# A change to a kernel

A Trainium2 kernel in raw Bass. Each change is traced through the code before it is run; then its result is given, and at the end why.

## The inputs

From the reference program:

~~~python
D_MODEL = 1024
BATCH = 1
SEQ = 1024
DEPTH = 1
HEAD_DIM = 64
H_GROUP = D_MODEL // 128
W_GROUP = H_GROUP * HEAD_DIM
N_GROUPS = 3
D_MIX = N_GROUPS * W_GROUP
D_IN = N_GROUPS * 4 * W_GROUP + H_GROUP
CHUNK = 64
N_LEFT_CHUNKS = 8
BAND = (N_LEFT_CHUNKS + 1) * CHUNK
REL_CLIP = 128
Q_BLOCK = 128
EPS = 1e-6
kernel_name = "hymba_style_sb_chunk_fox_hybrid"
_drawn_inputs = setup_inputs
def setup_inputs(seed: int = 0) -> dict:
    key = jax.random.key(seed)
    ks = jax.random.split(key, 10)
    f32 = jnp.float32
    x = jax.random.normal(ks[0], (BATCH, SEQ, D_MODEL), f32)
    norm_g = 1.0 + 0.02 * jax.random.normal(ks[1], (DEPTH, D_MODEL), f32)
    w_in = jax.random.normal(ks[2], (DEPTH, D_MODEL, D_IN), f32) * D_MODEL ** -0.5
    b_forget = 3.0 + 0.5 * jax.random.normal(ks[3], (DEPTH, H_GROUP), f32)
    q_norm_ch = 1.0 + 0.02 * jax.random.normal(ks[4], (DEPTH, HEAD_DIM), f32)
    k_norm_ch = 1.0 + 0.02 * jax.random.normal(ks[5], (DEPTH, HEAD_DIM), f32)
    q_norm_fox = 1.0 + 0.02 * jax.random.normal(ks[6], (DEPTH, HEAD_DIM), f32)
    k_norm_fox = 1.0 + 0.02 * jax.random.normal(ks[7], (DEPTH, HEAD_DIM), f32)
    rel_bias = 0.5 * jax.random.normal(ks[8], (DEPTH, H_GROUP, 2 * REL_CLIP + 1), f32)
    w_out = jax.random.normal(ks[9], (DEPTH, D_MIX, D_MODEL), f32) * D_MIX ** -0.5
    return {"x": x, "norm_g": norm_g, "w_in": w_in, "b_forget": b_forget,
            "q_norm_ch": q_norm_ch, "k_norm_ch": k_norm_ch,
            "q_norm_fox": q_norm_fox, "k_norm_fox": k_norm_fox,
            "rel_bias": rel_bias, "w_out": w_out}
def setup_inputs(seed=0):
    import zlib
    import numpy as np
    out = dict(_drawn_inputs(seed))
    spreads = {}
    factors = {'norm_g': 6.671,
     'q_norm_ch': 8.0,
     'k_norm_ch': 8.0,
     'q_norm_fox': 8.0,
     'k_norm_fox': 8.0,
     'rel_bias': 3.834}
    for name, (base, spread) in spreads.items():
        noise = np.random.default_rng([zlib.crc32(name.encode()), seed]).standard_normal(out[name].shape)
        drawn = base * np.exp(spread * noise) if base else spread * noise
        out[name] = __import__('jax').numpy.asarray(drawn.astype(out[name].dtype))
    for name, factor in factors.items():
        out[name] = (out[name] * factor).astype(out[name].dtype)
    return out
~~~

## The kernel

This version passes the check below. Parts that the changes do not touch are left out, as marked.

~~~python
from contextlib import ExitStack
import numpy as np
import concourse.bass as bass
from concourse import mybir
F32 = mybir.dt.float32
F32R = mybir.dt.float32r
ALU = mybir.AluOpType
ACT = mybir.ActivationFunctionType
AX = mybir.AxisListType
P = 128
SEQ = 1024
DM = 1024
HD = 64
HG = 8
WG = HG * HD
NGROUP = 3
DMIX = NGROUP * WG
RELW = 257
CHUNK = 64
WIN = 5
EPS = 1e-6
BIG_NEG = -1e30
# ... lines 23 to 28 stand in the diff
HALF = 512
RING = 3
REVW = P * WIN + P
def group(n):
    return n // (2 * TT * PPG)
# ... lines 34 to 38 left out
def score_parts(n):
    k0, nb = window(n)
    w = nb * P
    if w <= HALF:
        return 0, [(0, k0 * P, max(w, 256))]
    off = 256 if w == 640 else 0
    return off, [(off, k0 * P, HALF - off), (HALF, k0 * P + HALF - off, w + off - HALF)]
def chunks(n):
    nb = window(n)[1]
    return [(c, min(4, nb - c)) for c in range(0, nb, 4)]
# ... lines 49 to 109 stand in the diff
            steps += item
            if n < NB and j + 1 < PAIRS:
                t, k = divmod(done, KT)
                k1 = min(KT, k + UNIT0[r] + (i + 1) * UNITS[r] // len(items) - done)
                rest -= 1
                if k1 > k and rest < 0:
                    steps += [("project", j + 1, t, k, k1)] + ([("raw", j + 1, t)] if k1 == KT else [])
# ... lines 117 to 130 stand in the diff
def turns_of(step):
    if step[0] == "x":
        return 2
    if step[0] == "heads":
        return 1
    if step[0] == "turn":
        return 1
# ... lines 138 to 144 stand in the diff
for _s in PLAN:
    TURN0[_s], HI0[_s] = _t, _h
    _t += turns_of(_s)
    _h += turns_of(_s) if _s[0] != "fold" else 0
VGATE = {s[1:]: i for i, s in enumerate(s for s in PLAN if s[0] == "vgate")}
NORM = {s[1:]: i for i, s in enumerate(s for s in PLAN if s[0] == "norm")}
NORM_A = 2 * PPG
def wchunk(step):
    if step[0] == "weights":
        return step[1] * KT + step[2]
    return PAIRS * KT + 2 * step[2]
def build(nc, x, norm_g, w_in, b_forget, q_norm_ch, k_norm_ch, q_norm_fox, k_norm_fox, rel_bias, w_out, out):
    decay_d = nc.dram_tensor("decay_scratch", (HG, SEQ), F32).ap()
# ... lines 158 to 163 stand in the diff
        def sem(name):
            return ctx.enter_context(nc.semaphore(name))
        big = sb("big", [P, 2 * MT * DM], F32R)
        hT = [big[:, i * KT * SEQ:(i + 1) * KT * SEQ].rearrange("p (k s) -> p k s", k=KT) for i in range(2)]
        w0 = 2 * KT * SEQ
        wpair = [big[:, w0 + i * KT * HALF:w0 + (i + 1) * KT * HALF].rearrange("p (k c) -> p k c", k=KT)
                 for i in range(2)]
        wo = [big[:, i * MT * DM:(i + 1) * MT * DM].rearrange("p (k c) -> p k c", k=MT) for i in range(2)]
        wraw = sb("wraw", [P, 3, HALF])
        raw = sb("raw", [P, TT, HALF])
        stack = sb("stack", [P, 2, 3, SEQ], F32R)
        vst = sb("vst", [P, 2, TT, P], F32R)
        qks = sb("qks", [P, 2, TT, 2, HD])
        gate = sb("gate", [P, 2, TT, HD])
        zbuf = sb("zbuf", [P, 2, SEQ])
        rbuf = sb("rbuf", [P, 2, SEQ + 1])
        bias = sb("bias", [P, 2, SEQ])
        pt = sb("pt", [P, RING, 4, 2, P], F32R)
        mo = sb("mo", [P, 2, TT, HD])
        ident = sb("ident", [P, P])
        identr = sb("identr", [P, P], F32R)
        foldm = sb("foldm", [P, HD])
        mask = sb("mask", [P, 386], F32R)
        ocopy = sb("ocopy", [P, P])
# ... lines 188 to 194 stand in the diff
        bf = sb("bf", [HG, 1])
        psS = ctx.enter_context(nc.psum_tensor("psS", [P, 2, 2 * HALF], F32))
# ... lines 197 to 208 stand in the diff
        s_xn = sem("s_xn")
        s_wld = [sem(f"s_wld{i}") for i in range(3)]
        s_whi = sem("s_whi")
        s_wlo = sem("s_wlo")
        s_turn = sem("s_turn")
        s_hi = sem("s_hi")
        s_evac = sem("s_evac")
        s_proj = sem("s_proj")
        s_wk = sem("s_wk")
        s_raw = sem("s_raw")
# ... lines 219 to 222 left out
        s_qn = sem("s_qn")
        s_vhi = sem("s_vhi")
        s_vlo = sem("s_vlo")
        s_ge = sem("s_ge")
        s_gate = sem("s_gate")
        s_scores = sem("s_scores")
        s_sig = sem("s_sig")
        s_rem = sem("s_rem")
        s_w = sem("s_w")
# ... lines 232 to 238 left out
        s_mo = [sem(f"s_mo{i}") for i in range(4)]
# ... lines 240 to 242 left out
        s_fd = sem("s_fd")
        s_fa = sem("s_fa")
        s_sp = sem("s_sp")
        s_wf = sem("s_wf")
        s_scr = sem("s_scr")
# ... lines 248 to 265 stand in the diff
            return raw[:, 4 * u:4 * u + 4, (4 * s + f) * HD:(4 * s + f + 1) * HD]
        def nslot(n):
            a = 2 * TT * PPG
            return min(n, a), max(0, n - a)
        def last_turn(step):
            return TURN0[step] + turns_of(step)
        def turned(n):
            return last_turn(("turn", n, len(chunks(n)) - 1))
        def bias_loads(n):
            return n // (2 * TT) - PPG + 1
# ... lines 276 to 294 stand in the diff
                    g, jj = divmod(j, PPG)
                    src = w_in[0, k * P:(k + 1) * P, g * 4 * WG:(g + 1) * 4 * WG].rearrange(
                        "p (f c) -> p f c", f=4)[:, :, jj * P:(jj + 1) * P]
                    dst = wraw[:, c % 3, :].rearrange("p (f c) -> p f c", f=4)
                elif c < PAIRS * KT + 2 * MT:
                    k, i = divmod(c - PAIRS * KT, 2)
                    src = w_out[0, k * P:(k + 1) * P, i * HALF:(i + 1) * HALF]
                    dst = wraw[:, c % 3, :]
                else:
                    return
# ... lines 305 to 316 stand in the diff
                    sp.dma_start(gain[HD:P, t + 1:t + 2], k.rearrange("a d -> d a")).then_inc(s_gain, 16)
                sp.dma_start(bf[:, :], b_forget.rearrange("a h -> h a")).then_inc(s_gain, 16)
# ... lines 319 to 328 stand in the diff
                if step[0] == "forget":
                    sp.wait_ge(s_scr, 16)
                    for h in range(HG):
                        sp.dma_start(skew_d[h], rev_d[h:h + 1, :].broadcast_to([P, REVW])).then_inc(s_skew, 16)
                    sp.wait_ge(s_fd, 4)
                    sp.dma_start(decay_d, f_rows[0]).then_inc(s_scr, 16)
# ... lines 335 to 337 left out
                if step[0] == "heads" and step[1] >= PPG and step[3] == 0:
                    _, j, s, _ = step
# ... lines 340 to 342 left out
                    if j > PPG:
                        sp.wait_ge(s_z, nslot((j - 1) * 2 * TT + (s + 1) * TT)[1])
                    head = 2 * (j % PPG) + s
                    if j // PPG == 1:
                        src = bass.AP(skew_d[head].tensor, head * P * REVW + P - 1, [[REVW - 1, P], [1, P * WIN]])
                        sp.dma_start(bias[:, s, 0:P * WIN], src).then_inc(s_bias[s], 16)
                    else:
                        sp.dma_start(bias[:, s, :], decay_d[head:head + 1, :].broadcast_to([P, SEQ])
                                     ).then_inc(s_bias[s], 16)
                if step[0] == "fold" and step[1] % 4 == 3:
                    n = step[1]
                    h, u = n // TT, n % TT // 4
                    sp.wait_ge(s_evac, last_turn(step))
# ... lines 356 to 371 stand in the diff
            nc.gpsimd.memset(foldm[:, :], 0.0).then_inc(s_const, 1)
            nc.gpsimd.memset(bias[:, 0, 0:386], 0.0).then_inc(s_const, 1)
            nc.gpsimd.memset(mhalf[:, :], -0.5).then_inc(s_const, 1)
            nc.gpsimd.memset(rbuf[:, :, SEQ:SEQ + 1], 1.0).then_inc(s_const, 1)
# ... lines 376 to 378 left out
            nc.gpsimd.affine_select(out=foldm[:, :], in_=foldm[:, :], compare_op=ALU.not_equal, fill=0.5,
                                    base=0, pattern=[[-1, HD]], channel_multiplier=1).then_inc(s_const, 1)
            nc.gpsimd.affine_select(out=bias[:, 0, 0:386], in_=bias[:, 0, 0:386], compare_op=ALU.is_gt, fill=BIG_NEG,
                                    base=129, pattern=[[-1, 386]], channel_multiplier=1).then_inc(s_const, 1)
            pool.wait_ge(s_const, 8)
            nc.gpsimd.affine_select(out=foldm[:, :], in_=foldm[:, :], compare_op=ALU.not_equal, fill=0.5,
                                    base=-HD, pattern=[[-1, HD]], channel_multiplier=1).then_inc(s_const, 1)
            for step in PLAN:
# ... lines 387 to 393 stand in the diff
                    pool.wait_ge(s_ss, 2 * (j - PPG) + u + 1)
                    nc.gpsimd.tensor_tensor(rs[:, 16 * u:16 * u + 16], ms[:, 16 * u:16 * u + 16], mhalf[:, 0:16],
                                            ALU.pow).then_inc(s_rs, 1)
                if step[0] == "norm" and step[1] < PPG:
                    _, j, u = step
                    pool.wait_ge(s_raw, TT * j + 4 * u + 4)
                    if j:
                        pool.wait_ge(s_turn, last_turn(("heads", j - 1, 1, u)))
                    nc.gpsimd.tensor_copy(
                        qks[:, :, 4 * u:4 * u + 4, :, :].rearrange("p s t f c -> p t s (f c)"),
                        raw[:, 4 * u:4 * u + 4, :].rearrange("p t (s c) -> p t s c", s=2)[:, :, :, 0:P]).then_inc(s_qc, 1)
                    pool.wait_ge(s_qc, NORM[j, u] + 1)
                if step[0] == "vgate" and step[1] // PPG == 1 and step[3] == 0:
                    _, j, s, u = step
# ... lines 408 to 414 left out
        def _(act):
            act.wait_ge(s_const, 9)
            nc.scalar.activation(identr[:, :], ident[:, :], ACT.Copy).then_inc(s_const, 1)
            nc.scalar.activation(mask[:, :], bias[:, 0, 0:386], ACT.Copy).then_inc(s_const, 1)
            for step in PLAN:
# ... lines 420 to 432 stand in the diff
                        m = TURN0[step] + u
                        act.wait_ge(s_turn, m + 1)
                        nc.scalar.activation(hT[0][:, 4 * u:4 * u + 4, t * P:(t + 1) * P],
                                             psT[:, m % 2, :].rearrange("p (k q) -> p k q", k=4),
                                             ACT.Copy).then_inc(s_hi, 1)
                if kind == "forget":
                    act.wait_ge(s_wf, 16)
                    nc.scalar.activation(wf_hl[0], wf_raw, ACT.Copy).then_inc(s_fa, 1)
                    act.wait_ge(s_fd, 3)
# ... lines 442 to 446 left out
                if kind in ("weights", "wout"):
                    for i in range(1 if kind == "weights" else 2):
                        c = wchunk(step) + i
                        if kind == "weights":
                            dst = by_head(wpair[0][:, step[2], :])
                            src = wraw[:, c % 3, :].rearrange("p (f h c) -> p f h c", f=4, h=2)
                            if step[1]:
                                act.wait_ge(s_wk, KT * (step[1] - 1) + step[2] + 1)
                        else:
                            dst = wo[0][:, step[2], i * HALF:(i + 1) * HALF]
# ... lines 457 to 462 stand in the diff
                    _, j, t = step
                    i = j * TT + t
                    if t < TT - 1:
                        act.wait_ge(s_proj, j * (TT - 1) + t + 1)
                    else:
                        act.wait_ge(s_wk, KT * (j + 1))
                    if t % 4 == 0 and j:
                        act.wait_ge(s_vlo, VGATE[j - 1, 1, t // 4] + 1)
                        act.wait_ge(s_gate, VGATE[j - 1, 1, t // 4] + 1)
                        norms = NORM[j - 1, t // 4] + 1
                        if j <= PPG:
# ... lines 474 to 481 stand in the diff
                    act.wait_ge(s_turn, last_turn(("heads", j - 1, 1, u)))
                    act.wait_ge(s_raw, TT * j + 4 * u + 4)
                    nc.scalar.activation(qks[:, :, 4 * u:4 * u + 4, :, :].rearrange("p s t f c -> p t s (f c)"),
                                         raw[:, 4 * u:4 * u + 4, :].rearrange("p t (s c) -> p t s c", s=2)[:, :, :, 0:P],
                                         ACT.Square).then_inc(s_sq, 1)
                if kind == "heads":
                    _, j, s, u = step
                    g = j // PPG
                    m = TURN0[step]
                    cols = slice(u * HALF, (u + 1) * HALF)
# ... lines 492 to 497 left out
                    nc.scalar.activation(stack[0:HD, s, 0, cols], psT[0:HD, m % 2, :], ACT.Copy,
                                         scale=gain[0:HD, g:g + 1])
# ... lines 500 to 533 left out
                if kind == "values":
                    n = step[1]
                    act.wait_ge(s_pv, CHUNK0[n + 1])
                    nc.scalar.activation(ocopy[:, :], psO[:, 0:P], ACT.Copy).then_inc(s_oc, 1)
                if kind == "turn":
                    _, n, u = step
# ... lines 540 to 542 left out
                    if ci >= RING:
                        act.wait_ge(s_pv, ci - RING + 1)
                    act.wait_ge(s_turn, m + 1)
                    nc.scalar.activation(pt[:, ci % RING, 0:nb, 0, :],
# ... lines 547 to 583 stand in the diff
                        m = TURN0[step] + u
                        dve.wait_ge(s_hi, HI0[step] + u + 1)
                        ks, q = slice(4 * u, 4 * u + 4), slice(t * P, (t + 1) * P)
                        nc.vector.tensor_tensor(hT[1][:, ks, q], psT[:, m % 2, :].rearrange("p (k q) -> p k q", k=4),
                                                hT[0][:, ks, q].bitcast(F32), ALU.subtract).then_inc(s_evac, 1)
                if kind == "forget":
                    dve.wait_ge(s_fa, 1)
                    nc.vector.tensor_tensor(wf_hl[1], wf_raw, wf_hl[0].bitcast(F32), ALU.subtract).then_inc(s_fd, 1)
                    dve.wait_ge(s_f, 1)
                    nc.vector.tensor_scalar(f_rows[1], psS[0:HG, 0, :], bf[:, 0:1], -1.0, ALU.add,
                                            ALU.mult).then_inc(s_fd, 1)
# ... lines 595 to 705 left out
                if kind == "fold":
# ... lines 707 to 719 left out
                    dve.wait_ge(s_turn, m + 1)
                    src = psT[:, m % 2, 0:HD]
                    if group(n):
                        nc.vector.scalar_tensor_tensor(out=mo[:, s, b, :], in0=src, scalar=small[:, n % 4, 3:4],
                                                       in1=gate[:, s, b, :], op0=ALU.mult,
                                                       op1=ALU.mult).then_inc(s_evac, 1)
# ... lines 726 to 748 stand in the diff
            for step in PLAN:
                kind = step[0]
                if kind == "x":
                    t = step[1]
                    pe.wait_ge(s_xn, t + 1)
                    for u in range(2):
                        m = TURN0[step] + u
                        if m >= 2:
# ... lines 757 to 763 stand in the diff
                    pe.wait_ge(s_evac, 2 * TT)
                    for u in range(2):
                        for i, (a, b) in enumerate(((0, 0), (0, 1), (1, 0))):
                            for k in range(KT):
                                ins = nc.tensor.matmul(psS[0:HG, 0, u * HALF:(u + 1) * HALF], wf_hl[a][:, k, :],
                                                       hT[b][:, k, u * HALF:(u + 1) * HALF],
                                                       start=(i == 0 and k == 0), stop=(i == 2 and k == KT - 1))
                    ins.then_inc(s_f, 1)
                if kind == "project":
                    _, j, t, k0, k1 = step
# ... lines 774 to 844 left out
                if kind == "turn":
                    _, n, u = step
# ... lines 847 to 851 left out
                    else:
                        pe.wait_ge(s_w, a)
                    pe.wait_ge(s_evac, m - 1)
                    for i in range(nb):
                        ins = nc.tensor.transpose(psT[:, m % 2, i * P:(i + 1) * P],
                                                  zbuf[:, n % 2, (c + i) * P:(c + i + 1) * P], ident[:, :])
                    ins.then_inc(s_turn, 1)
                if kind == "fold":
                    n = step[1]
                    m = TURN0[step]
                    pe.wait_ge(s_os, n + 1)
                    pe.wait_ge(s_evac, m - 1)
# ... lines 864 to 893 stand in the diff
    import numpy as _np
    import concourse.bacc as _bacc
    from concourse import mybir as _mybir
    from concourse.bass_utils import run_bass_kernel_spmd as _run
    nc = _bacc.Bacc("TRN2", target_bir_lowering=False, num_devices=1)
    arrays, args = {}, []
    for name in _INS:
        a = _np.ascontiguousarray(inputs[name])
        arrays[f"in_{name}_dram"] = a
        args.append(nc.dram_tensor(f"in_{name}_dram", a.shape, _mybir.dt.from_np(a.dtype), kind="ExternalInput").ap())
    args.append(nc.dram_tensor("out_0_dram", (1, SEQ, DM), _mybir.dt.float32, kind="ExternalOutput").ap())
# ... lines 905 to 907 left out
~~~

## The check

Each version is built for the chip and then run in the instruction-level simulator with its race detector on. The run must end, and the outputs must be finite and agree with the reference within bounds. A version can fail by a data race, a semaphore race, a deadlock, NaN or inf, wrong values, a read of memory that it has not written, or a refusal by the build. The simulator fills memory that was never written with NaN and refuses most reads of bytes that still belong to an earlier tile.

## Change 1, to the kernel above

~~~diff
--- before.py
+++ after.py
@@ -23,6 +23,7 @@
 KT = DM // P
 TT = SEQ // P
 MT = DMIX // P
+MF = 8
 PAIRS = NGROUP * HG // 2
 PPG = HG // 2
 NB = PAIRS * 2 * TT
@@ -49,61 +50,74 @@
 CHUNK0 = [0]
 for _n in range(NB):
     CHUNK0.append(CHUNK0[-1] + len(chunks(_n)))
+HEADS_AT = {(0, 1): 1, (1, 0): 3, (1, 1): 5}
+VGATE_AT = {(1, 0): 1, (0, 1): 1, (1, 1): 4}
+NORM_AT = 0
+AHEAD = {"stats": 9, "norm": 10, "heads": 11, "vgate": 11}
 def extras(j, r):
     found = []
-    if r == 0:
-        if j:
-            found.append([("norm", j, 1)])
-        if j + 1 < PAIRS:
-            found.append([("weights", j + 1, KT - 2), ("weights", j + 1, KT - 1)])
-    if r == 1:
-        found += [[("vgate", j, 1, 0)], [("heads", j, 0, 1)], [("vgate", j, 0, 1)]]
-    if r == 3:
-        found.append([("heads", j, 1, 0)])
-    if r == 4:
-        found.append([("vgate", j, 1, 1)])
-    if r == 5:
-        found.append([("heads", j, 1, 1)])
+    if r == NORM_AT and j:
+        found.append([("norm", j, 1)])
+    if r == 0 and j + 1 < PAIRS:
+        found.append([("weights", j + 1, KT - 2), ("weights", j + 1, KT - 1)])
+    found += [[("vgate", j, s, u)] for (s, u), at in VGATE_AT.items() if at == r]
+    found += [[("heads", j, s, u)] for (s, u), at in HEADS_AT.items() if at == r]
     if j + 1 < PAIRS:
-        if r in (9, 15) and j + 1 >= PPG:
+        if r in (AHEAD["stats"], 15) and j + 1 >= PPG:
             found.append([("stats", j + 1, r // 15)])
-        if r == 10:
-            found.append([("norm", j + 1, 0)])
-        if r == 11:
-            found += [[("heads", j + 1, 0, 0)], [("vgate", j + 1, 0, 0)]]
+        for kind in ("norm", "heads", "vgate"):
+            if r == AHEAD[kind]:
+                found.append([(kind, j + 1, 0) if kind == "norm" else (kind, j + 1, 0, 0)])
     if 13 <= r and j + 2 < PAIRS:
         found.append([("weights", j + 2, k) for k in (2 * (r - 13), 2 * (r - 13) + 1)])
-    if r < MT and j + 1 == PAIRS:
-        found.append([("wout", 0, r)])
+    if j + 2 == PAIRS and r == 15:
+        found.append([("wout", 0, 0), ("wout", 0, 1)])
+    if j + 1 == PAIRS and r < 4:
+        found.append([("wout", 0, 2 * r + 2), ("wout", 0, 2 * r + 3)])
+    if j + 1 == PAIRS and r == 1:
+        found.append([("mixed", 0, 0, 0), ("mixed", 0, 0, 1)])
     return found
 def plan():
-    steps = [("square", 0), ("square", 1)]
+    steps = [("square", 0), ("scale", 0), ("square", 1)]
     for t in range(TT):
         steps.append(("x", t))
+        if t == 2:
+            steps.append(("constants",))
+        if t < 4:
+            steps += [("weights", 0, 2 * t), ("weights", 0, 2 * t + 1)]
+        if t + 1 < TT:
+            steps.append(("scale", t + 1))
         if t + 2 < TT:
             steps.append(("square", t + 2))
-        if t < 4:
-            steps += [("weights", 0, 2 * t), ("weights", 0, 2 * t + 1)]
-        if t >= 4:
+        if 1 <= t <= 4:
+            steps.append(("project", 0, 0, 2 * t - 2, 2 * t))
+            if t == 4:
+                steps.append(("raw", 0, 0))
+        elif t > 4:
             steps += [("project", 0, t - 4, 0, KT), ("raw", 0, t - 4)]
     for t in range(4, TT):
+        if t == 4:
+            steps.append(("norm", 0, 0))
         steps += [("project", 0, t, 0, KT), ("raw", 0, t)]
-    steps += [("norm", 0, 0), ("norm", 0, 1), ("heads", 0, 0, 0), ("vgate", 0, 0, 0)]
+        if t == 5:
+            steps.append(("forget", 0))
+        if t == 6:
+            steps += [("heads", 0, 0, 0), ("vgate", 0, 0, 0)]
+    steps.append(("norm", 0, 1))
     steps += [("weights", 1, k) for k in range(KT - 2)]
-    steps.append(("forget", 0))
     for n in range(NB + 3):
         j, r = divmod(n, 2 * TT)
-        items = []
+        kinds = {"S": [], "F": [], "V": [], "T": [], "X": []}
         if n < NB:
-            items.append([("scores", n)])
+            kinds["S"] = [[("scores", n)]]
+            kinds["X"] = extras(j, r)
         if n >= 3:
-            items.append([("fold", n - 3)])
+            kinds["F"] = [[("fold", n - 3)]]
         if 2 <= n < NB + 2:
-            items.append([("values", n - 2)])
+            kinds["V"] = [[("values", n - 2)]]
         if 1 <= n < NB + 1:
-            items += [[("turn", n - 1, u)] for u in range(len(chunks(n - 1)))]
-        if n < NB:
-            items += extras(j, r)
+            kinds["T"] = [[("turn", n - 1, u)] for u in range(len(chunks(n - 1)))]
+        items = [item for kind in ORDER for item in kinds[kind]]
         if r == 0:
             done = rest = 0
         for i, item in enumerate(items):
@@ -117,14 +131,38 @@
                     done += k1 - k
                     if k1 == KT:
                         rest = REST
-    steps.append(("mixed", 0))
+            if n < NB and j + 1 == PAIRS:
+                rest -= 1
+                until = OUT_UNIT0[r] + (i + 1) * OUT_UNITS[r] // len(items)
+                while done < until and rest < 0:
+                    i2, k = divmod(done, MF)
+                    k1 = min(MF, k + until - done)
+                    steps.append(("first", i2, k, k1))
+                    for mark, u in ((4, 0), (10, 1)):
+                        at = 2 * MF * (i2 // 2) + mark
+                        if done < at <= done + k1 - k and i2 // 2 + 1 < TT:
+                            steps.append(("mixed", 0, i2 // 2 + 1, u))
+                    done += k1 - k
+                    if k1 == MF:
+                        steps.append(("part", i2))
+                        rest = REST
+    while done < 2 * TT * MF:
+        i2, k = divmod(done, MF)
+        steps += [("first", i2, k, MF), ("part", i2)]
+        done += MF - k
+    steps += [("wout", 0, MT - 2), ("wout", 0, MT - 1), ("mixed", 1, 0, 0)]
     for t in range(TT):
         if t + 1 < TT:
-            steps.append(("mixed", t + 1))
+            steps.append(("mixed", 1, t + 1, 0))
         steps.append(("out", t))
     return steps
 UNITS = [4, 4, 5, 5, 5, 4, 4, 3, 5, 5, 5, 4, 4, 4, 3, 0]
 REST = 1
+OUT_UNITS = [0, 0, 8, 8, 9, 9, 9, 9, 9, 9, 9, 9, 10, 10, 10, 10]
+OUT_UNIT0 = [sum(OUT_UNITS[:r]) for r in range(2 * TT + 1)]
+assert OUT_UNIT0[-1] == 2 * TT * MF
+XB = 6
+ORDER = "SFVTX"
 UNIT0 = [sum(UNITS[:r]) for r in range(2 * TT + 1)]
 assert UNIT0[-1] == KT * TT
 PLAN = plan()
@@ -138,7 +176,7 @@
     if step[0] == "fold":
         return 1
     if step[0] == "mixed":
-        return MT // 4
+        return 1
     return 0
 TURN0, HI0 = {}, {}
 _t = _h = 0
@@ -158,6 +196,7 @@
     rev_d = nc.dram_tensor("bias_scratch", (HG, REVW), F32).ap()
     skew_d = nc.dram_tensor("skew_scratch", (HG, P, REVW), F32).ap()
     mix_d = nc.dram_tensor("mixed_scratch", (SEQ, DMIX), F32).ap()
+    part_d = nc.dram_tensor("part_scratch", (SEQ, DM), F32).ap()
     with ExitStack() as ctx:
         def sb(name, shape, dt=F32):
             return ctx.enter_context(nc.sbuf_tensor(name, shape, dt))
@@ -188,7 +227,7 @@
         osum = sb("osum", [P, 2, P])
         gain = sb("gain", [P, NGROUP])
         small = sb("small", [P, 4, 4])
-        xs = sb("xs", [P, 2, 2])
+        xs = sb("xs", [P, 4, 2])
         ms = sb("ms", [P, 32])
         rs = sb("rs", [P, 32])
         mhalf = sb("mhalf", [P, 32])
@@ -197,12 +236,18 @@
         psT = ctx.enter_context(nc.psum_tensor("psT", [P, 2, HALF], F32))
         psO = ctx.enter_context(nc.psum_tensor("psO", [P, HALF], F32))
         psP = ctx.enter_context(nc.psum_tensor("psP", [P, HALF], F32))
-        mixin = raw[:, :, :].rearrange("p a b -> p (a b)")
-        mixT = [[stack[:, i, :, :].rearrange("p a b -> p (a b)")[:, q * DMIX:(q + 1) * DMIX] for q in range(2)]
-                for i in range(2)]
+        mixF = [rbuf[:, i, 0:MF * P] for i in range(2)]
+        mixFT = [[big[:, (i * MT + MT - 2) * DM + q * MF * P:(i * MT + MT - 2) * DM + (q + 1) * MF * P]
+                  for i in range(2)] for q in range(2)]
+        piece = [raw[:, i, :] for i in range(4)]
+        mixL = [qks[:, :, :, :, :].rearrange("p s t f c -> p (s t f c)"), zbuf[:, :, :].rearrange("p a b -> p (a b)")]
+        mixLT = [[stack[:, 0, i, q * HALF:(q + 1) * HALF] for i in range(2)] for q in range(2)]
+        total = [raw[:, 4:6, :].rearrange("p a b -> p (a b)"), raw[:, 6:8, :].rearrange("p a b -> p (a b)"),
+                 rbuf[:, 0, 0:SEQ], rbuf[:, 1, 0:SEQ]]
         s_const = sem("s_const")
+        s_gx = sem("s_gx")
         s_gain = sem("s_gain")
-        s_x = [sem(f"s_x{i}") for i in range(4)]
+        s_x = [sem(f"s_x{i}") for i in range(XB)]
         s_xsq = sem("s_xsq")
         s_ms = sem("s_ms")
         s_rs = sem("s_rs")
@@ -248,18 +293,25 @@
         s_skew = sem("s_skew")
         s_rev = sem("s_rev")
         s_revd = sem("s_revd")
-        s_out = [sem("s_out0"), sem("s_out1")]
-        s_mx = [sem("s_mx0"), sem("s_mx1")]
+        s_mxf = [sem("s_mxf0"), sem("s_mxf1")]
+        s_xr = [sem(f"s_xr{i}") for i in range(4)]
+        s_first = sem("s_first")
+        s_half = sem("s_half")
+        s_part = [sem(f"s_part{i}") for i in range(4)]
+        s_mxl = [sem("s_mxl0"), sem("s_mxl1")]
+        s_tot = [sem(f"s_tot{i}") for i in range(4)]
         s_oacc = sem("s_oacc")
         s_res = sem("s_res")
-        s_xr = [sem("s_xr0"), sem("s_xr1")]
+        s_out = [sem(f"s_out{i}") for i in range(4)]
         wf_raw = ocopy[:, 0:KT * HG].rearrange("p (k c) -> p k c", k=KT)
         wf_hl = [pt[:, 0, i, 0, 0:KT * HG].rearrange("p (k c) -> p k c", k=KT) for i in range(2)]
         f_rows = [bias[0:HG, 0, :], bias[0:HG, 1, :], rbuf[0:HG, 0, 0:SEQ], rbuf[0:HG, 1, 0:SEQ]]
         rel_row = osum[0:HG, :, :].rearrange("p a b -> p (a b)")
         rev_row = mo[0:HG, :, :, :].rearrange("p a b c -> p (a b c)")[:, 0:REVW]
         gx = bias[:, 1, :]
-        xt = [raw[:, 2 * i:2 * i + 2, :].rearrange("p a b -> p (a b)") for i in range(4)]
+        xt = [zbuf[:, 0, :], zbuf[:, 1, :], qks[:, 0, :, :, :].rearrange("p t f c -> p (t f c)"),
+              qks[:, 1, :, :, :].rearrange("p t f c -> p (t f c)"), gate[:, :, :, :].rearrange("p s t c -> p (s t c)"),
+              rbuf[:, 1, 0:SEQ]]
         def by_head(w):
             return w.rearrange("p (h f c) -> p f h c", h=2, f=4)
         def part(f, s, u):
@@ -276,19 +328,25 @@
         block = ctx.enter_context(nc.Block())
         @block.sync
         def _(sp):
-            def load_mixed(t):
+            def load_first(t):
                 if t % 4 == 0:
-                    sp.wait_ge(s_mo[t // 2], 16 * PAIRS)
-                    sp.wait_ge(s_mo[t // 2 + 1], 16 * PAIRS)
+                    sp.wait_ge(s_mo[t // 2], 16 * MF)
+                    sp.wait_ge(s_mo[t // 2 + 1], 16 * MF)
                 if t >= 2:
-                    sp.wait_ge(s_turn, last_turn(("mixed", t - 2)))
-                sp.dma_start(mixin[:, (t % 2) * DMIX:(t % 2 + 1) * DMIX],
-                             mix_d[t * P:(t + 1) * P, :]).then_inc(s_mx[t % 2], 16)
-                if t < 2:
-                    sp.wait_ge(s_turn, turned(NB - 2 + t))
-                else:
-                    sp.wait_ge(s_res, t - 1)
-                sp.dma_start(zbuf[:, t % 2, :], x[0, t * P:(t + 1) * P, :]).then_inc(s_xr[t % 2], 16)
+                    sp.wait_ge(s_turn, last_turn(("mixed", 0, t - 2, 1)))
+                sp.dma_start(mixF[t % 2], mix_d[t * P:(t + 1) * P, 0:MF * P]).then_inc(s_mxf[t % 2], 16)
+            def load_residual(i):
+                t, c = divmod(i, 2)
+                if i >= 4:
+                    sp.wait_ge(s_part[i % 4], 16 * (i // 4))
+                sp.dma_start(piece[i % 4], x[0, t * P:(t + 1) * P, c * HALF:(c + 1) * HALF]).then_inc(s_xr[i % 4], 16)
+            def load_last(u):
+                sp.wait_ge(s_mo[2 * u], 16 * PAIRS)
+                sp.wait_ge(s_mo[2 * u + 1], 16 * PAIRS)
+                src = mix_d[u * HALF:(u + 1) * HALF, MF * P:DMIX].rearrange("(t p) c -> p t c", p=P)
+                sp.dma_start(mixL[u].rearrange("p (t c) -> p t c", t=4), src).then_inc(s_mxl[u], 16)
+            def load_total(t):
+                sp.dma_start(total[t % 4], part_d[t * P:(t + 1) * P, :]).then_inc(s_tot[t % 4], 16)
             def load_weights(c):
                 if c < PAIRS * KT:
                     j, k = divmod(c, KT)
@@ -305,12 +363,15 @@
                 if c >= 3:
                     sp.wait_ge(s_wlo, c - 2)
                 sp.dma_start(dst, src).then_inc(s_wld[c % 3], 16)
-            sp.dma_start(xt[0], x[0, 0:P, :]).then_inc(s_x[0], 16)
-            sp.dma_start(gx, norm_g[0:1, :].broadcast_to([P, DM])).then_inc(s_gain, 16)
-            for t in range(1, 4):
-                sp.dma_start(xt[t], x[0, t * P:(t + 1) * P, :]).then_inc(s_x[t], 16)
-            for c in range(3):
-                load_weights(c)
+            def load_x(t):
+                sp.dma_start(xt[t % XB], x[0, t * P:(t + 1) * P, :]).then_inc(s_x[t % XB], 16)
+            load_x(0)
+            sp.dma_start(gx, norm_g[0:1, :].broadcast_to([P, DM])).then_inc(s_gx, 16)
+            load_weights(0)
+            load_weights(1)
+            load_x(1)
+            load_weights(2)
+            load_x(2)
             with nc.allow_non_contiguous_dma(reason="the gains, once"):
                 for t, (q, k) in enumerate(((q_norm_ch, k_norm_ch), (q_norm_fox, k_norm_fox))):
                     sp.dma_start(gain[0:HD, t + 1:t + 2], q.rearrange("a d -> d a")).then_inc(s_gain, 16)
@@ -319,10 +380,11 @@
             sp.dma_start(wf_raw, w_in[0, :, NGROUP * 4 * WG:].rearrange("(k p) c -> p k c", p=P)).then_inc(s_wf, 16)
             sp.dma_start(rel_row, rel_bias[0, :, 1:RELW]).then_inc(s_rev, 16)
             for step in PLAN:
-                if step[0] == "x" and step[1] + 4 < TT:
-                    t = step[1] + 4
-                    sp.wait_ge(s_turn, 2 * (t - 3))
-                    sp.dma_start(xt[t % 4], x[0, t * P:(t + 1) * P, :]).then_inc(s_x[t % 4], 16)
+                if step[0] == "x" and step[1] + 3 < TT:
+                    t = step[1] + 3
+                    if t >= XB:
+                        sp.wait_ge(s_turn, 2 * (t - XB + 1))
+                    load_x(t)
                 if step == ("x", 4):
                     sp.wait_ge(s_revd, 2)
                     sp.dma_start(rev_d, rev_row).then_inc(s_scr, 16)
@@ -356,16 +418,51 @@
                     sp.dma_start(mix_d[u * HALF:(u + 1) * HALF, h * HD:(h + 1) * HD].rearrange("(t p) c -> p t c", p=P),
                                  mo[:, slot(n), 4 * u:4 * u + 4, :]).then_inc(s_mo[2 * u + slot(n)], 16)
                     if n == NB - 5:
-                        for t in range(2):
-                            load_mixed(t)
+                        sp.wait_ge(s_turn, last_turn(("heads", PAIRS - 1, 1, 1)))
+                        load_last(0)
+                    if n == NB - 1:
+                        sp.wait_ge(s_turn, turned(n))
+                        load_last(1)
+                if step == ("mixed", 0, 0, 0):
+                    sp.wait_ge(s_w, 2 * TT * PPG)
+                    load_first(0)
+                    load_first(1)
+                    for k in ((s_vlo, VGATE[PAIRS - 1, 1, 0] + 1), (s_gate, VGATE[PAIRS - 1, 1, 0] + 1),
+                              (s_qn, NORM[PAIRS - 1, 0] - NORM_A + 1)):
+                        sp.wait_ge(*k)
+                    for i in range(4):
+                        load_residual(i)
+                if step[0] == "mixed" and step[1] == 0 and step[3] == 1 and step[2] + 2 < TT:
+                    load_first(step[2] + 2)
+                if step[0] == "part":
+                    i = step[1]
+                    t, c = divmod(i, 2)
+                    sp.wait_ge(s_half, i + 1)
+                    sp.dma_start(part_d[t * P:(t + 1) * P, c * HALF:(c + 1) * HALF],
+                                 piece[i % 4]).then_inc(s_part[i % 4], 16)
+                    if 1 <= i and i + 3 < 2 * TT:
+                        load_residual(i + 3)
+                    if i in (2 * TT - 5, 2 * TT - 1):
+                        if i == 2 * TT - 5:
+                            sp.wait_ge(s_vlo, VGATE[PAIRS - 1, 1, 1] + 1)
+                            sp.wait_ge(s_gate, VGATE[PAIRS - 1, 1, 1] + 1)
+                            sp.wait_ge(s_qn, NORM[PAIRS - 1, 1] - NORM_A + 1)
+                        else:
+                            sp.wait_ge(s_turn, last_turn(("mixed", 0, TT - 1, 1)))
+                        for q in range(4):
+                            sp.wait_ge(s_part[q], 16 * (2 if i == 2 * TT - 5 else 4))
+                        u = 0 if i == 2 * TT - 5 else 2
+                        load_total(u)
+                        load_total(u + 1)
                 if step[0] == "out":
                     t = step[1]
-                    if t + 2 < TT:
-                        load_mixed(t + 2)
                     sp.wait_ge(s_res, t + 1)
-                    sp.dma_start(out[0, t * P:(t + 1) * P, :], rbuf[:, t % 2, 0:SEQ]).then_inc(s_out[t % 2], 16)
+                    sp.dma_start(out[0, t * P:(t + 1) * P, :], total[t % 4]).then_inc(s_out[t % 4], 16)
+                    if t >= 1 and t + 3 < TT:
+                        sp.wait_ge(s_out[(t - 1) % 4], 16)
+                        load_total(t + 3)
             for o in s_out:
-                sp.wait_ge(o, 16 * (TT // 2))
+                sp.wait_ge(o, 16 * (TT // 4))
         @block.gpsimd
         def _(pool):
             nc.gpsimd.memset(ident[:, :], 0.0).then_inc(s_const, 1)
@@ -387,7 +484,7 @@
                 if step[0] == "square":
                     t = step[1]
                     pool.wait_ge(s_ms, t + 1)
-                    nc.gpsimd.tensor_tensor(xs[:, t % 2, 1:2], xs[:, t % 2, 0:1], mhalf[:, 0:1],
+                    nc.gpsimd.tensor_tensor(xs[:, t % 4, 1:2], xs[:, t % 4, 0:1], mhalf[:, 0:1],
                                             ALU.pow).then_inc(s_rs, 1)
                 if step[0] == "stats":
                     _, j, u = step
@@ -420,13 +517,13 @@
                 kind = step[0]
                 if kind == "square":
                     t = step[1]
-                    act.wait_ge(s_x[t % 4], 16 * (t // 4 + 1))
+                    act.wait_ge(s_x[t % XB], 16 * (t // XB + 1))
                     if t:
                         act.wait_ge(s_xsq, t)
-                    if t >= 2:
-                        act.wait_ge(s_xn, t - 1)
-                    nc.scalar.activation(rbuf[:, 0, 0:SEQ], xt[t % 4], ACT.Square,
-                                         accum_out=xs[:, t % 2, 0:1]).then_inc(s_xsq, 1)
+                    if t >= 4:
+                        act.wait_ge(s_xn, t - 3)
+                    nc.scalar.activation(rbuf[:, 0, 0:SEQ], xt[t % XB], ACT.Square,
+                                         accum_out=xs[:, t % 4, 0:1]).then_inc(s_xsq, 1)
                 if kind == "x":
                     t = step[1]
                     for u in range(2):
@@ -457,6 +554,8 @@
                             src = wraw[:, c % 3, :]
                             if step[2] == 0:
                                 act.wait_ge(s_wk, KT * PAIRS)
+                            if step[2] == MT - 2:
+                                act.wait_ge(s_first, 2 * TT)
                         act.wait_ge(s_wld[c % 3], 16 * (c // 3 + 1))
                         nc.scalar.activation(dst, src, ACT.Copy).then_inc(s_whi, 1)
                 if kind == "raw":
@@ -474,8 +573,6 @@
                             act.wait_ge(s_qc, norms)
                         else:
                             act.wait_ge(s_qn, norms - NORM_A)
-                    if j == 0:
-                        act.wait_ge(s_turn, 2 * (t // 2 + 5))
                     nc.scalar.activation(raw[:, t, :], psP[:, :], ACT.Copy).then_inc(s_raw, 1)
                 if kind == "stats":
                     _, j, u = step
@@ -547,37 +644,48 @@
                                          psT[:, m % 2, 0:nb * P].rearrange("p (b q) -> p b q", b=nb),
                                          ACT.Copy).then_inc(s_hi, 1)
                 if kind == "mixed":
-                    t = step[1]
-                    if t == 0:
-                        act.wait_ge(s_scores, NB)
-                    if t >= 2:
-                        act.wait_ge(s_oacc, t - 1)
-                    for u in range(MT // 4):
-                        m = TURN0[step] + u
-                        act.wait_ge(s_turn, m + 1)
-                        nc.scalar.activation(mixT[t % 2][0][:, u * HALF:(u + 1) * HALF], psT[:, m % 2, :],
-                                             ACT.Copy).then_inc(s_hi, 1)
+                    _, h, t, u = step
+                    if h == 0:
+                        dst = mixFT[t % 2][0][:, u * HALF:(u + 1) * HALF]
+                        if t == 0:
+                            act.wait_ge(s_wk, KT * PAIRS)
+                        if t >= 2:
+                            act.wait_ge(s_first, 2 * (t - 1))
+                    else:
+                        dst = mixLT[t % 2][0]
+                        if t == 0:
+                            act.wait_ge(s_scores, NB)
+                        if t >= 2:
+                            act.wait_ge(s_oacc, t - 1)
+                    m = TURN0[step]
+                    act.wait_ge(s_turn, m + 1)
+                    nc.scalar.activation(dst, psT[:, m % 2, :], ACT.Copy).then_inc(s_hi, 1)
         @block.vector
         def _(dve):
-            nc.vector.memset(gain[0:HD, 0:1], HD ** -0.5)
-            nc.vector.memset(gain[HD:P, 0:1], 1.0).then_inc(s_revd, 1)
-            dve.wait_ge(s_gain, 6 * 16)
-            dve.wait_ge(s_revd, 1)
-            nc.vector.tensor_scalar(gain[0:HD, 1:3], gain[0:HD, 1:3], HD ** -0.5, None, ALU.mult).then_inc(s_fd, 1)
-            dve.wait_ge(s_rev, 16)
-            nc.vector.tensor_copy(rev_row[:, 0:HALF], rel_row[:, RELW - 2:RELW - 1].broadcast_to([HG, HALF]))
-            nc.vector.tensor_copy(rev_row[:, HALF:HALF + RELW - 2], rel_row[:, 0:RELW - 2][:, ::-1])
-            nc.vector.memset(rev_row[:, HALF + RELW - 2:REVW], 0.0).then_inc(s_revd, 1)
             for step in PLAN:
                 kind = step[0]
                 if kind == "square":
                     t = step[1]
                     dve.wait_ge(s_xsq, t + 1)
-                    nc.vector.tensor_scalar(xs[:, t % 2, 0:1], xs[:, t % 2, 0:1], 1.0 / DM, EPS, ALU.mult,
+                    nc.vector.tensor_scalar(xs[:, t % 4, 0:1], xs[:, t % 4, 0:1], 1.0 / DM, EPS, ALU.mult,
                                             ALU.add).then_inc(s_ms, 1)
+                if kind == "scale":
+                    t = step[1]
+                    if t == 0:
+                        dve.wait_ge(s_gx, 16)
                     dve.wait_ge(s_rs, t + 1)
-                    nc.vector.scalar_tensor_tensor(out=xt[t % 4], in0=xt[t % 4], scalar=xs[:, t % 2, 1:2], in1=gx,
+                    nc.vector.scalar_tensor_tensor(out=xt[t % XB], in0=xt[t % XB], scalar=xs[:, t % 4, 1:2], in1=gx,
                                                    op0=ALU.mult, op1=ALU.mult).then_inc(s_xn, 1)
+                if kind == "constants":
+                    nc.vector.memset(gain[0:HD, 0:1], HD ** -0.5)
+                    nc.vector.memset(gain[HD:P, 0:1], 1.0).then_inc(s_revd, 1)
+                    dve.wait_ge(s_gain, 5 * 16)
+                    dve.wait_ge(s_revd, 1)
+                    nc.vector.tensor_scalar(gain[0:HD, 1:3], gain[0:HD, 1:3], HD ** -0.5, None, ALU.mult).then_inc(s_fd, 1)
+                    dve.wait_ge(s_rev, 16)
+                    nc.vector.tensor_copy(rev_row[:, 0:HALF], rel_row[:, RELW - 2:RELW - 1].broadcast_to([HG, HALF]))
+                    nc.vector.tensor_copy(rev_row[:, HALF:HALF + RELW - 2], rel_row[:, 0:RELW - 2][:, ::-1])
+                    nc.vector.memset(rev_row[:, HALF + RELW - 2:REVW], 0.0).then_inc(s_revd, 1)
                 if kind == "x":
                     t = step[1]
                     for u in range(2):
@@ -726,23 +834,21 @@
                     else:
                         nc.vector.tensor_tensor(mo[:, s, b, :], src, gate[:, s, b, :], ALU.mult).then_inc(s_evac, 1)
                 if kind == "mixed":
-                    t = step[1]
-                    for u in range(MT // 4):
-                        m = TURN0[step] + u
-                        dve.wait_ge(s_hi, HI0[step] + u + 1)
-                        nc.vector.tensor_tensor(mixT[t % 2][1][:, u * HALF:(u + 1) * HALF], psT[:, m % 2, :],
-                                                mixT[t % 2][0][:, u * HALF:(u + 1) * HALF].bitcast(F32),
-                                                ALU.subtract).then_inc(s_evac, 1)
+                    _, h, t, u = step
+                    hi, lo = (w[:, u * HALF:(u + 1) * HALF] for w in (mixFT if h == 0 else mixLT)[t % 2])
+                    dve.wait_ge(s_hi, HI0[step] + 1)
+                    nc.vector.tensor_tensor(lo, psT[:, TURN0[step] % 2, :], hi.bitcast(F32),
+                                            ALU.subtract).then_inc(s_evac, 1)
+                if kind == "part":
+                    i = step[1]
+                    dve.wait_ge(s_xr[i % 4], 16 * (i // 4 + 1))
+                    dve.wait_ge(s_first, i + 1)
+                    nc.vector.tensor_tensor(piece[i % 4], psP[:, :], piece[i % 4], ALU.add).then_inc(s_half, 1)
                 if kind == "out":
                     t = step[1]
+                    dve.wait_ge(s_tot[t % 4], 16 * (t // 4 + 1))
                     dve.wait_ge(s_oacc, t + 1)
-                    dve.wait_ge(s_xr[t % 2], 16 * (t // 2 + 1))
-                    if t < 2:
-                        dve.wait_ge(s_w, 2 * TT * PPG)
-                    else:
-                        dve.wait_ge(s_out[t % 2], 16 * (t // 2))
-                    nc.vector.tensor_tensor(rbuf[:, t % 2, 0:SEQ], psS[:, t % 2, :], zbuf[:, t % 2, :],
-                                            ALU.add).then_inc(s_res, 1)
+                    nc.vector.tensor_tensor(total[t % 4], psS[:, t % 2, :], total[t % 4], ALU.add).then_inc(s_res, 1)
         @block.tensor
         def _(pe):
             pe.wait_ge(s_const, 11)
@@ -757,7 +863,7 @@
                             pe.wait_ge(s_evac, m - 1)
                         for i in range(4):
                             ins = nc.tensor.transpose(psT[:, m % 2, i * P:(i + 1) * P],
-                                                      xt[t % 4][:, (4 * u + i) * P:(4 * u + i + 1) * P], ident[:, :])
+                                                      xt[t % XB][:, (4 * u + i) * P:(4 * u + i + 1) * P], ident[:, :])
                         ins.then_inc(s_turn, 1)
                 if kind == "forget":
                     pe.wait_ge(s_fd, 2)
@@ -864,30 +970,53 @@
                     nc.tensor.matmul(psT[:, m % 2, 0:HD], osum[:, n % 2, :], foldm[:, :], start=True,
                                      stop=True).then_inc(s_turn, 1)
                 if kind == "mixed":
-                    t = step[1]
-                    pe.wait_ge(s_mx[t % 2], 16 * (t // 2 + 1))
-                    for u in range(MT // 4):
-                        m = TURN0[step] + u
-                        pe.wait_ge(s_evac, m - 1)
-                        for i in range(4):
-                            c = (t % 2) * DMIX + (4 * u + i) * P
-                            ins = nc.tensor.transpose(psT[:, m % 2, i * P:(i + 1) * P], mixin[:, c:c + P], ident[:, :])
-                        ins.then_inc(s_turn, 1)
+                    _, h, t, u = step
+                    m = TURN0[step]
+                    if h == 0:
+                        pe.wait_ge(s_mxf[t % 2], 16 * (t // 2 + 1))
+                        src = mixF[t % 2][:, u * HALF:(u + 1) * HALF]
+                    else:
+                        pe.wait_ge(s_mxl[t // 4], 16)
+                        src = mixL[t // 4][:, (t % 4) * HALF:(t % 4 + 1) * HALF]
+                    pe.wait_ge(s_evac, m - 1)
+                    for i in range(4):
+                        ins = nc.tensor.transpose(psT[:, m % 2, i * P:(i + 1) * P], src[:, i * P:(i + 1) * P],
+                                                  ident[:, :])
+                    ins.then_inc(s_turn, 1)
+                if kind == "first":
+                    _, i, k0, k1 = step
+                    t, c = divmod(i, 2)
+                    if k0 == 0:
+                        pe.wait_ge(s_evac, last_turn(("mixed", 0, t, 1)))
+                        if i == 0:
+                            pe.wait_ge(s_raw, TT * PAIRS)
+                        else:
+                            pe.wait_ge(s_half, i)
+                    for k in range(k0, k1):
+                        if t == 0:
+                            pe.wait_ge(s_wlo, PAIRS * KT + 2 * k + c + 1)
+                        for q, (a, b) in enumerate(((0, 0), (0, 1), (1, 0))):
+                            ins = nc.tensor.matmul(psP[:, :], mixFT[t % 2][a][:, k * P:(k + 1) * P],
+                                                   wo[b][:, k, c * HALF:(c + 1) * HALF],
+                                                   start=(k == 0 and q == 0), stop=(k == MF - 1 and q == 2))
+                    if k1 == MF:
+                        ins.then_inc(s_first, 1)
                 if kind == "out":
                     t = step[1]
-                    pe.wait_ge(s_evac, last_turn(("mixed", t)))
+                    pe.wait_ge(s_evac, last_turn(("mixed", 1, t, 0)))
                     if t == 0:
-                        pe.wait_ge(s_wlo, PAIRS * KT + 2 * MT)
                         pe.wait_ge(s_z, NB - 2 * TT * PPG)
                     if t >= 2:
                         pe.wait_ge(s_res, t - 1)
-                    for c in range(2):
-                        for k in range(MT):
+                    for k in range(MF, MT):
+                        if t == 0:
+                            pe.wait_ge(s_wlo, PAIRS * KT + 2 * k + 2)
+                        cols = slice((k - MF) * P, (k - MF + 1) * P)
+                        for c in range(2):
                             for q, (a, b) in enumerate(((0, 0), (0, 1), (1, 0))):
-                                ins = nc.tensor.matmul(psS[:, t % 2, c * HALF:(c + 1) * HALF],
-                                                       mixT[t % 2][a][:, k * P:(k + 1) * P],
+                                ins = nc.tensor.matmul(psS[:, t % 2, c * HALF:(c + 1) * HALF], mixLT[t % 2][a][:, cols],
                                                        wo[b][:, k, c * HALF:(c + 1) * HALF],
-                                                       start=(k == 0 and q == 0), stop=(k == MT - 1 and q == 2))
+                                                       start=(k == MF and q == 0), stop=(k == MT - 1 and q == 2))
                     ins.then_inc(s_oacc, 1)
 _INS = ["x", "norm_g", "w_in", "b_forget", "q_norm_ch", "k_norm_ch", "q_norm_fox", "k_norm_fox", "rel_bias", "w_out"]
 def kernel(**inputs):
~~~

### Trace

1. The diff, hunk by hunk.
 - `MF = 8`: K-tiles of the first part of the output product.
 - Plan: tables for `extras`; `wout` moved; new steps `scale`, `constants`, `first`, `part` and a four-field `mixed`; `forget`, `norm(0,0)`, `heads(0,0,0)` earlier; `project(0,0)` in four pieces.
 - `turns_of("mixed")` is 1.
 - DRAM `part_d`; `xs` has 4 slots.
 - Views: `mixF` on `rbuf`, `mixFT` in `big`, `piece` and `total` on `raw`/`rbuf`, `mixL` on `qks`/`zbuf`, `mixLT` on `stack`. Semaphores to match.
 - `xt` moves off `raw` to `zbuf`, `qks`, `gate`, `rbuf[:,1]` (XB = 6).
 - SP: new loads, stores and waits. Pool and ACT: `xs` index, `mixed`, a removed `raw` wait, a `wout` wait. DVE: setup moved to `constants`, `part`, `out`. PE: `mixed`, `first`, `out`.

2. Constants. `s_gain` loses the gx load: four gains and `bf` make 80, and `dve.wait_ge(s_gain, 5 * 16)` matches. gx has `s_gx` and scale 0 waits 16. `s_revd` still goes 1, 2; SP waits 2 at `("x", 4)`, and `constants` follows x 2, needing only DMAs issued before SP's loop. `s_fd` is 1 there, 2 and 3 in `forget`, 4 for SP. Can a head read `gain` before its memset? Heads(0,0,0) follows norm, raw and projections of x 3, whose evacuation DVE does after `constants`. Ordered.

3. Front pipeline. DVE order: square 0, scale 0, square 1, x 0, scale 1, square 2, x 1. Scale t+1 needs `s_rs` t+2, which Pool gives after DVE's square t+1, already issued. `xs[t%4]`: ACT square 4 waits `s_xn` >= 1, scale 0 done. Square 7 waits 4. The cycle closes nowhere.

4. x loads. SP step x 0 loads tile 3; x 2 loads 5; x 3 loads 6 into `zbuf[:,0]` after `s_turn` >= 2, both turns of x 0; x 4 loads 7 after 4. Square 6 waits `s_x[0]` >= 32. ACT's square scratch is `rbuf[:,0]`, while `xt[5]` is `rbuf[:,1,0:SEQ]`; Pool's memset is column SEQ. Disjoint.

5. Does norm(0,0), now early, overwrite `xt[2]`/`xt[3]` in `qks` before their transposes? Pool waits `s_raw` >= 4; raw(0,3) follows project(0,3), issued on PE after x 7. The Trainium skill's TensorE page states matmuls complete in program order, so x 2 and x 3 are read. `gate` (`xt[4]`) closes through the same raw. `zbuf` is rewritten only after scores, behind x 7 on PE. The dropped `s_turn` wait before `raw` guarded the old `xt` home only.

6. Early projections. project(0,0) takes k 0-2 after x 1, when weights 0, 1 are in the plan; 2-4 after weights 4, 5; 6-8 at t=4 after weights 6, 7. Its waits are in left-out lines; pieces with k0 > 0 already occur for later pairs. `forget` sits after raw(0,5): PE waits `s_evac` 16, all x turns issued earlier, and psS is not yet in use. `f_rows[3]` is written after `s_f`, behind x 5.

7. `wout` timing. UNIT0[15] = 64, so the last pair's projections are in the plan by the end of r=14 of pair 10; `wout` 0, 1 come at r=15 and ACT waits `s_wk` 96. Chunks stay sequential after weights(11,7). Rows 0-9 of both `wo` halves do not meet `mixFT`, which lies in rows 10, 11. Row 10 waits `s_first` >= 16, all first products; DVE's low half follows `s_whi`.

8. Plan of `first`. Units sum to 16 + 72 + 40 = 128. At r=2, with six items the untils are 1, 2, 4, 5, 6, 8: k 6, 7 come only after `wout` 6, 7, the last item; with five items 1, 3, 4, 6, 8, the same. So no wait on `s_wlo` points forward in the plan. Marks at 16t+4 and 16t+10 put both `mixed(0,t+1,u)` before tile t+1 begins at 16(t+1). At r=15, done goes 118, 120, rests once, then 124, 126, 128. The t=7 marks, 100 and 106, fall in the loop.

9. `mixF`. `s_mo[2u+s]` gets one store per pair; columns 0-1023 are heads 0-15, pairs 0-7, so 16·8 = 128 fits. Could a later store fill the count early? The skill's DMA page warns of two DMAs in flight on one semaphore. Pair 7's stores are 3 pairs old, but age alone is no order; whether fold's reuse of `mo` waits on `s_mo` is left out (707-719). The same stores' counts are later waited in full, 192. That point stays with unseen lines. `rbuf` is guarded by `s_w` 64, the count the old output also used before writing it. Reloads wait the turn of `mixed(0,t-2,1)`.

10. `mixFT` and psP. ACT waits `s_wk` 96 at t=0, and `s_first` 2(t-1) after: t=2 needs products 0, 1; t=7 needs 12. PE's `first` i waits `s_evac` through `mixed(0,t,1)`, plus `s_raw` 96 at i=0 and `s_half` i after, so psP is never restarted under DVE's read. Each chain starts at k=0, q=0 and stops at k=7, q=2; the intervening transposes use psT.

11. `piece` is `raw[:,0:4]`. Before its loads SP waits `s_vlo`, `s_gate` and `s_qn` for half 0 of pair 11, the set ACT uses before overwriting `raw`. vgate(11,1,0) is earlier in the same r=1 extras. Residual 4 comes at part 1, waiting `s_part[0]` 16; residual 15 at part 12, waiting `s_part[3]` 48. Stores wait `s_half`.

12. `total`. At part 11, each `s_part` >= 32 covers parts 0-7; stores 8-11 came after residuals that had waited 32, so the count is unambiguous. `raw[4:8]` is released by the half-1 waits. At part 15 all reach 64 and `mixed(0,7,1)` has turned, so totals 2, 3 may take `rbuf`. Out t=1..4 loads totals 4..7 after `s_out[t-1]` 16. Final waits of 32 match two stores each.

13. `mixL`. `load_last(0)` at fold 187 waits `s_mo[0]`, `s_mo[1]` 192: folds 179 and 187 are the last two of half 0. `qks` is free after heads(11,1,1), r=5. `load_last(1)` at 191 waits `turned(191)` for `zbuf`, and folds 183, 191. Both buffers hold 2048 = 4·512 values.

14. The end. `mixLT` on `stack[:,0,0:2]` waits `s_scores` NB, then `s_oacc`. PE's `out` has its c groups in different banks, starts at k=8, and waits `s_wlo` 96+2k+2 per k. DVE adds psS to `total`: one PSUM input. Part product plus x plus k 8-11 is the full sum. Each SP wait refers to its own step or earlier, so SP's blocking adds no cycle. `xs` grows 16 bytes.

15. No fault was met. The riskiest new access is SP's load into `rbuf` through `load_first` while pair 11 still runs; `sp.wait_ge(s_w, 2 * TT * PPG)` closes it on the printed evidence, with the left-out `mo` lines as residual risk. The forecast is a pass.

Verdict before the run: it passes the check (chance of passing: 83 in 100).

### Result

The version failed with a data race.

~~~text
RaceCondition: Single-core race (core 0)
READ(big) without proper synchronization with prior op WRITE(big) which is Activation instruction #1251, but this READ is only synchronized with Activation instructions through #1250.
Prior Instruction I-3846 : ACT Activation wait:S[s_wld2]>=624 out=[dt.float32r@big_set+10240:[[24576, 128], [1, 512]]] in=[dt.float32@wraw_set+1024:[[1536, 128], [1, 512]], 0, 1, 0] func=ActivationFunctionType.Copy  update:S[s_whi]++1
Current Instruction I-15746 :  PE Matmult wait:S[s_wlo]>=97 out=[dt.float32@psP_set:[[512, 128], [1, 512]]] in=[dt.float32r@big_set:[[24576, 128], [1, 512]], dt.float32r@big_set+10240:[[24576, 128], [1, 128]]] start_tensor_calc=True stop_tensor_calc=False tile_size=(128, 128) tile_position=(0, 0) 
~~~

## Trying a fix

The prior write is ACT's `wout` chunk 116: 624 = 16 * 39, slot 2, so row 10 of `wo[0]` at big+10240. The read is PE's product `first` 0: `s_wlo` >= 97, `psP`, `mixFT[0][0]` at the same place. ACT waits for `s_first` >= 16, so this must be a second `first` 0. In `plan`, n runs to NB + 2, and n = NB = 192 gives r = 0, so `done = rest = 0` wipes the finished count of 128. The added `while done < 2 * TT * MF` then appends all sixteen products and parts again, and ACT's wait counts only the first set. The repair tried here is to keep `done` beyond NB. Guarding the reset does that and keeps the loop as a catch-up for real leftovers; the extra SP and DVE `part` steps vanish too.

~~~diff
--- before.py
+++ after.py
@@ -119,5 +119,5 @@
             kinds["T"] = [[("turn", n - 1, u)] for u in range(len(chunks(n - 1)))]
         items = [item for kind in ORDER for item in kinds[kind]]
-        if r == 0:
+        if r == 0 and n < NB:
             done = rest = 0
         for i, item in enumerate(items):
~~~

With `done` still 128 after n = 191, the catch-up loop adds nothing, so each product occurs once and `s_first` >= 16 covers every read of `mixFT`. Pair starts below NB still reset the count, so projections stay as planned. No turn count moves, since `first` and `part` have none. What remains is the tail after `wout` 10, which the failed run may not have reached: `mixL`, `total` and the final `out` waits. Their printed waits match their counts. Chance of passing: 86 in 100.

The patched version passed the check.

The run confirms the guard on the reset: with each product planned once, the reported race is gone and no other failure shows in the tail. The patched version was not run on a chip. The patch cures the fault by dropping repeated `first` and `part` steps; it adds no wait and gives up no overlap or part of the change. The tail loop stays and is now empty. The passing run reported nothing about the `s_mo` count of step 9, but the order of those stores still rests on left-out lines.

## Why change 1 failed

The rule that decides the case, from the code and the message: a wait on a count that an earlier round already reached orders nothing new. The duplicate products pass their waits on old counts, and the first round alone meets ACT's wait for `s_first` >= 16, so nothing orders their reads either before or after ACT's write.

Before the change the reset past the last pair did no harm, because `done` was read only under `if n < NB and j + 1 < PAIRS`.

A chip would be harmed (not run). In the second round `s_half` and `s_part` are already met, so SP stores stale `piece` data over `part_d`.

The trace in hindsight. Step 8 traced `done` to 128 at r=15 and stopped there, without running the three extra trips of `range(NB + 3)`, although `if r == 0:` with `done = rest = 0` stands as context in the diff. Working out 192 % 16 = 0 would have shown the reset.

Five steps fall with it. Step 7 called `s_first` >= 16 "all first products", though 32 are issued. Step 10 said psP is never restarted under DVE's read, but in the second round `s_half` >= i is already true. Steps 11 and 12 took the `piece` and `s_part` counts as unambiguous, which holds for one round only. Step 14's full sum needs each row of `part_d` to keep the first round's store, which the second round overwrites. In the patched version there is one round. Step 13's buffers are not at issue here.

To carry over. When a change adds code that reads a plan counter after a loop, run the loop's drain trips past the last full period by hand and check whether a reset in the loop fires again there.
